# A change to a kernel

A Trainium2 kernel in Tile. Each change is traced through the code before it is run; then its result is given, and at the end why.

## The inputs

From the reference program:

~~~python
D_MODEL = 1024
BATCH = 1
SEQ = 512
DEPTH = 1
CHUNK = 64
Q_BLOCK = 128
ROPE_THETA = 500000.0
EPS = 1e-6
NEG = -1e30
MLA_HEADS = 8
MLA_Q_LORA = 384
MLA_KV_LORA = 256
MLA_NOPE = 64
MLA_ROPE = 32
MLA_V = 64
DSA_HEADS = 8
DSA_HEAD_DIM = 64
DSA_ROT = DSA_HEAD_DIM // 4
IDX_HEADS = 8
IDX_DIM = 64
IDX_ROT = IDX_DIM // 4
DSA_TOPK_MAX = 256
N_GROUPS = 8
EXPERTS_PER_GROUP = 4
N_EXPERTS = N_GROUPS * EXPERTS_PER_GROUP
EXPERT_FF = 256
TOPK_IN_GROUP = 2
IN_SIZES = (
    MLA_Q_LORA,
    MLA_KV_LORA,
    MLA_ROPE,
    DSA_HEADS * DSA_HEAD_DIM,
    DSA_HEADS * DSA_HEAD_DIM,
    DSA_HEADS * DSA_HEAD_DIM,
    IDX_HEADS * IDX_DIM,
    IDX_DIM,
    IDX_HEADS,
    D_MODEL,
    D_MODEL,
)
IN_WIDTH = sum(IN_SIZES)
DEPTH_2 = 2
HEAD_DIM = 128
ROT_DIM = HEAD_DIM // 4
DIL_PAIRS = ((128, 1), (512, 4), (2048, 16))
N_GROUPS_2 = len(DIL_PAIRS)
A_HEADS = D_MODEL // HEAD_DIM
A_WIDTH = A_HEADS * HEAD_DIM
A_QKV = N_GROUPS_2 * A_WIDTH
B_KEY = 128
B_VAL = 128
def setup_inputs(seed=0):
    out = dict(first_inputs(seed))
    for name, value in second_inputs(seed + 1).items():
        if name != "x":
            out[name + "_2"] = value
    return out
def setup_inputs(seed=0):
    import zlib
    import numpy as np
    out = dict(_drawn_inputs(seed))
    spreads = {}
    factors = {'mla_q_norm_g': 3.529,
     'mla_kv_norm_g': 2.89,
     'b_router_group': 4.009,
     'b_router_expert': 4.466,
     'q_gain_a_2': 8.0,
     'k_gain_a_2': 8.0,
     'mem_norm_gain_2': 8.0,
     'mem_q_gain_2': 8.0,
     'mem_k_gain_2': 8.0,
     'o_gain_b_2': 8.0}
    for name, (base, spread) in spreads.items():
        noise = np.random.default_rng([zlib.crc32(name.encode()), seed]).standard_normal(out[name].shape)
        drawn = base * np.exp(spread * noise) if base else spread * noise
        out[name] = __import__('jax').numpy.asarray(drawn.astype(out[name].dtype))
    for name, factor in factors.items():
        out[name] = (out[name] * factor).astype(out[name].dtype)
    return out
~~~

## The kernel

This version passes the check below. Parts that the changes do not touch are left out, as marked.

~~~python
import itertools
import math
from contextlib import ExitStack
import numpy as np
import concourse.bass as bass
import concourse.tile as tile
from concourse import mybir
from concourse.bass import ds
F32 = mybir.dt.float32
F32R = mybir.dt.float32r
BF = mybir.dt.bfloat16
I32 = mybir.dt.int32
U8 = mybir.dt.uint8
AF = mybir.ActivationFunctionType
OP = mybir.AluOpType
# ... lines 16 to 22 left out
NS = 64
def _units_k(w, kk):
    K, N = w.shape
    return np.ascontiguousarray(w.reshape(K // (128 * kk), kk, 128, N).transpose(0, 2, 1, 3))
def _units_n(w):
    K, N = w.shape
# ... lines 29 to 31 left out
def _rope_tables(n, half):
    inv = (THETA ** (-np.arange(half, dtype=np.float64) * 2.0 / (2 * half))).astype(np.float32)
    ang = (np.arange(n, dtype=np.float32)[:, None] * inv[None, :]).astype(np.float32).astype(np.float64)
# ... lines 35 to 37 left out
def _constants():
    c = {}
    c["ident"] = np.eye(128, dtype=np.float32)
# ... lines 41 to 45 left out
    c["iota"] = np.broadcast_to(np.arange(128, dtype=np.float32), (128, 128)).copy()
# ... lines 47 to 54 left out
    rows = np.concatenate([cosk.T, cosk.T, -sink.T, sink.T], 0) * sc
    tb[:64, 0] = sc
    tb[64:, 0] = rows
    tb[:64, 1] = rows
# ... lines 59 to 70 left out
    inv = (THETA ** (-np.arange(0, 32, 2, dtype=np.float64) / 32)).astype(np.float32)
# ... lines 72 to 78 left out
def layout(I):
# ... lines 80 to 108 left out
    wr = np.concatenate([f("w_router_group")[0], f("w_router_expert")[0]], 1)
    L["w_r"] = _units_k(wr, 8)[0]
# ... lines 111 to 127 left out
    for hp in range(4):
        hs = slice(2 * hp, 2 * hp + 2)
# ... lines 130 to 149 left out
    pos = f("positions_2")[0]
    L["pos"] = np.concatenate([pos.reshape(4, 128).T, pos.reshape(128, 4)], 1)
# ... lines 152 to 159 left out
    L["rows"] = np.concatenate([f("final_norm_g"),
                                f("q_gain_a_2")[0][:, :32].reshape(-1), f("k_gain_a_2")[0][:, :32].reshape(-1)])
    L.update(_constants())
    return {n: np.ascontiguousarray(a) for n, a in L.items()}
V_MIX, V_QN, V_KVN, V_A, V_B, V_MA, V_MB = 0, 8, 11, 13, 21, 29, 37
V_QG, V_KG, V_OG, V_MQ, V_MK, V_L0, V_L1, V_FFN, V_FIN = 45, 48, 51, 52, 54, 56, 64, 72, 80
N_VEC = 88
# ... lines 167 to 173 stand in the diff
        ap, name = self.plan[i]
        pool, tag, n = self.lanes[name][:3]
        if tag == "h":
            raw = [pool.tile([128, 512], F32, name="hraw", tag=tag, bufs=16) for _ in range(2)]
            for k in range(2):
                self.nc.sync.dma_start(raw[k], ap[:, k, :])
        else:
            raw = pool.tile([128] + list(ap.shape[1:]), F32, name=name + "raw", tag=tag, bufs=n)
            self.nc.sync.dma_start(raw, ap)
        self.raw.append(raw)
    def _split(self, i):
        nc, raw = self.nc, self.raw[i]
        pool, _, _, tag, n, every = self.lanes[self.plan[i][1]]
        self.raw[i] = None
        if not tag:
            self.done.append([raw[k] if isinstance(raw, list) else raw[:, k, :] for k in range(2)])
            return
        hi = pool.tile(list(raw.shape), F32R, name=tag + "hi", tag=tag + "hi", bufs=n)
        lo = pool.tile(list(raw.shape), F32R, name=tag + "lo", tag=tag + "lo", bufs=n)
        nc.scalar.activation(hi, raw, AF.Copy)
        self.count[tag] = self.count.get(tag, 0) + 1
        eng = nc.gpsimd if every and self.count[tag] % every == 0 else nc.vector
        eng.tensor_tensor(lo, raw, hi.bitcast(F32), OP.subtract)
        self.done.append((hi, lo))
    def _held(self, tag, upto):
        n = 0
        for j in range(self.pos, upto):
            _, raw, _, part, _, _ = self.lanes[self.plan[j][1]]
            n += raw == tag and (not part or j >= len(self.done))
            n += bool(part) and tag in (part + "hi", part + "lo")
        return n
    def advance(self):
        moved = True
        while moved:
            moved = False
            i, d = len(self.raw), len(self.done)
            if i < min(self.pos + self.ahead, len(self.plan)) and self.plan[i][1] in self.lanes:
                _, raw, raws, _, _, _ = self.lanes[self.plan[i][1]]
# ... lines 212 to 218 stand in the diff
                    moved = True
    def get(self):
        i = self.pos
        self.advance()
        self.pos += 1
        r = self.done[i]
        self.done[i] = None
        return r
    def rows(self, n):
        out = []
        for _ in range(n):
# ... lines 230 to 236 stand in the diff
BESIDE = ((0, 1), (1, 1))
BESIDE_B = (2, 1)
BEST = {3: 9, 2: 12, 1: 15}
FIRST = "mmmmmmmmmmmmxxxxhhh"
SHARES = ((48, dict(m=12, x=4, h=3, p=5, q=5, w=3, t=4)), (160, dict(m=12, x=4, h=3, p=5, q=5, w=3)),
          (176, dict(m=12, x=4, h=3)), (192, dict(m=12, h=3)))
MR = 12
def _dealt():
    out, due = list(FIRST), {}
    for end, shares in SHARES:
        total = sum(shares.values())
        while len(out) < end:
            for k, n in shares.items():
                due[k] = due.get(k, 0.0) + n / total
            k = max(shares, key=lambda z: due[z])
            due[k] -= 1.0
            out.append({"w": "v"}.get(k, k))
    return out
def build(tc, A, out, dbg=None):
# ... lines 256 to 258 left out
    V, S, G, T = nc.vector, nc.scalar, nc.gpsimd, nc.tensor
    cst = ctx.enter_context(tc.tile_pool(name="cst", bufs=1))
    wp = ctx.enter_context(tc.tile_pool(name="wp", bufs=1))
    xp = ctx.enter_context(tc.tile_pool(name="xp", bufs=1))
    ps = ctx.enter_context(tc.tile_pool(name="ps", bufs=1, space=PSUM))
    dr = ctx.enter_context(tc.tile_pool(name="dr", bufs=1, space=bass.MemoryType.DRAM))
# ... lines 265 to 270 left out
    def otp():
        return ps.tile([128, 512], F32, name="oT", tag="oT", bufs=1)
    def tap(name, ap, i=None):
        if name in dbg:
            d = dbg[name] if i is None else dbg[name][i]
            nc.sync.dma_start(d, ap)
    def load(pool, name, shape, dtype=F32):
        t = pool.tile(shape, dtype, name="c_" + name)
        nc.sync.dma_start(t, A[name])
        return t
    ident = load(cst, "ident", [128, 128])
# ... lines 282 to 284 left out
    def vec(c, n=1):
        return vecs[:, c:c + n]
    def rsq(pool, ss, n, name="rs", eps=None, ring=""):
        m = ss.shape[1]
        t = pool.tile([128, 4], F32, name=name + "a", tag="rsqa" + ring, bufs=2)
        r = pool.tile([128, 4], F32, name=name, tag="rsq" + ring, bufs=3)
        if eps is None:
            V.tensor_scalar(t[:, :m], ss, 1.0 / n, EPS, OP.mult, OP.add)
        elif eps.shape[1] == 1:
            V.tensor_scalar(t[:, :m], ss, 1.0 / n, eps, OP.mult, OP.add)
        else:
            V.scalar_tensor_tensor(t[:, :m], ss, 1.0 / n, eps, op0=OP.mult, op1=OP.add)
        G.tensor_tensor(r[:, :m], t[:, :m], mhalf[:, :m], OP.pow)
        return r
    def mm3(p, a, b, start, stop):
        T.matmul(p, a[0], b[0], start=start, stop=False)
        T.matmul(p, a[0], b[1], start=False, stop=False)
        T.matmul(p, a[1], b[0], start=False, stop=stop)
    def split(pool, src, tag, bufs, scale=None):
        n = src.shape[1]
        hi = pool.tile([128, n], F32R, name=tag + "h", tag=tag, bufs=bufs)
        lo = pool.tile([128, n], F32R, name=tag + "l", tag=tag, bufs=bufs)
        if scale is None:
            S.activation(hi, src, AF.Copy)
            V.tensor_tensor(lo, src, hi.bitcast(F32), OP.subtract)
        else:
            S.activation(hi, src, AF.Copy, scale=scale)
            V.scalar_tensor_tensor(lo, src, scale, hi.bitcast(F32), op0=OP.mult, op1=OP.subtract)
        return hi, lo
    def row_scale(pool, xs, n=1024):
        ss = pool.tile([128, 8], F32, name="ss", tag="ss", bufs=2)
        for c, x in enumerate(xs):
            junk = pool.tile([128, 1280], F32, name="junk", tag="PT", bufs=2)
            S.activation(junk[:, :n], x, AF.Square, accum_out=ss[:, c:c + 1])
        return rsq(pool, ss[:, :len(xs)], n)
    def transposed(xs, gain, pool, tag, bufs, nk=8, banks=(), tps=None, more=None, before=None):
        w = 128 * len(xs)
        tps = tps or [bank() for bank in banks]
        for c, x in enumerate(xs):
            if before:
                before(c)
            for k, tp in enumerate(tps):
                T.transpose(tp[:, c * 128:c * 128 + 128], x[:, k * 128:k * 128 + 128], ident)
        res = []
        for k in range(nk):
            if k < len(tps):
                tp = tps[k]
            else:
                tp = (more or tpp)()
                for c, x in enumerate(xs):
                    T.transpose(tp[:, c * 128:c * 128 + 128], x[:, k * 128:k * 128 + 128], ident)
# ... lines 336 to 341 left out
        V.scalar_tensor_tensor(t, t, EPS, t, op0=OP.mult, op1=OP.mult)
        return t
    def norm_tiles(pool, r, combed):
        R = memp.tile([128, 4], F32, name="R", tag="R", bufs=1)
        V.tensor_copy(R, r[:, :4])
        RB = memp.tile([128, 512], F32, name="RB", tag="RB", bufs=1)
        p = tpp()
        for c in range(4):
            T.matmul(p[:, c * 128:c * 128 + 128], R[:, c:c + 1].to_broadcast([128, 128]), ident, start=True, stop=True)
        S.activation(RB, p, AF.Copy)
        nrm.update(R=R, RB=RB, E=eps_of(R, "E"))
        if combed:
            RC = memp.tile([128, 4], F32, name="RC", tag="RC", bufs=1)
            for c in range(4):
                jk = pool.tile([128, 128], F32, name="hjk", tag="hjk", bufs=1)
                V.tensor_tensor_reduce(jk, RB[:, c::4], ident, 1.0, 0.0, OP.mult, OP.add, RC[:, c:c + 1])
            nrm.update(RC=RC, EC=eps_of(RC, "EC"))
    def run(c):
        return slice(c * 128, c * 128 + 128)
    def comb(c):
        return slice(c, None, 4)
    def memory_steps(ws, mT, consume, banks):
        p = [bank() for bank in banks]
        for u in range(4):
            w = ws.rows(1)
            for k in range(2):
                for c in range(2):
                    kk = 2 * u + k
                    mm3(p[c], tuple(z[:, run(c)] for z in mT[kk]), w[k], kk == 0, kk == 7)
                    if kk < 7:
# ... lines 372 to 375 left out
    def natural_wide(ws, hT, N, consume, banks):
        w = ws.rows(4)
        pp = [bank() for bank in banks]
        for k in range(8):
            for c in range(4):
                mm3(pp[c][:, :N], tuple(z[:, run(c)] for z in hT[k]), w[k], k == 0, k == 7)
        for c in range(4):
            consume(c, pp[c][:, :N])
    def natural_steps(ws, hT, N, consume, nunits=4, toks=run, banks=None):
        w = ws.rows(nunits)
        nk = len(w)
        for c in range(hT[0][0].shape[1] // 128):
# ... lines 388 to 395 left out
    def natural(*args, **kw):
        for _ in natural_steps(*args, **kw):
            pass
    def columns_steps(ws, hT, n, consume, nk=8):
        for j in range(n):
            hi, lo = ws.get()
            p = acc()
            w = hT[0][0].shape[1]
# ... lines 404 to 409 left out
    def columns(*args, **kw):
        for _ in columns_steps(*args, **kw):
# ... lines 412 to 417 left out
    def pump(steps, n=None):
        if n != 0:
            for i, _ in enumerate(steps):
                if i + 1 == n:
                    return
    def xtile(name):
        return xp.tile([128, 1024], F32, name=name, tag="xn", bufs=4)
    def rows_plan(ap):
        return [ap[i] for i in range(ap.shape[0])]
    plan1 = []
    for n in ("w_cq", "w_ckv", "w_qi"):
        plan1 += rows_plan(A[n])
    plan1 += rows_plan(A["w_uq"])[:4] + [A["w_uk"][0]] + rows_plan(A["w_uv"])
    plan1 += rows_plan(A["w_uq"])[4:] + [A["w_uk"][1]]
    for n in ("w_qb", "w_kb", "w_vb"):
        plan1 += rows_plan(A[n])
# ... lines 434 to 466 left out
    ws = Stream(nc, [(ap, "w") for ap in plan1 + kv0] + moe_u + plan2, ahead=3)
# ... lines 468 to 473 left out
    def softmax_tile(pool, pieces, W, tag, bufs=3):
# ... lines 475 to 481 left out
        S.activation(pt, pt, AF.Exp, bias=st[:, 0:1], scale=-1.0, accum_out=st[:, 2:3])
# ... lines 483 to 485 left out
    def swap_rope(pool, dst, src, tab, nh, half, eng, tag):
        a = pool.tile([128, nh, 2 * half], F32, name="ra", tag=tag + "a", bufs=1)
        b = pool.tile([128, nh, 2 * half], F32, name="rb", tag=tag + "b", bufs=1)
        bc = lambda ap: ap[:, None, :].to_broadcast([128, nh, ap.shape[1]])
# ... lines 490 to 493 left out
    def outproj(yT, xs, view, after=None):
# ... lines 495 to 497 left out
        for n in range(2):
            pp = [acc(), acc(), scp(), scp()]
            for u in range(nk // 2):
                hi, lo = ws.get()
                for c in range(4):
                    for k in range(2):
                        kk = 2 * u + k
# ... lines 505 to 575 left out
    def head_norm(pool, p, nh, tag, bufs, eps=None, ring=""):
# ... lines 577 to 585 left out
    memp = ctx.enter_context(tc.tile_pool(name="memp", bufs=1))
    hp_ = ctx.enter_context(tc.tile_pool(name="hp", bufs=1))
    c1 = ExitStack()
    ph = c1.enter_context(tc.tile_pool(name="ph1", bufs=1, reuse_waits="tile"))
    def chunk(tag, bufs, dtype=F32, pool=None, shape=None):
        return (pool or ph).tile(shape or [128, 512], dtype, name=tag, tag=tag, bufs=bufs)
# ... lines 592 to 596 left out
        ws.ahead = ahead
        ws.advance()
    ws.ahead = 8
# ... lines 600 to 603 left out
    R, RB = nrm["R"], nrm["RB"]
# ... lines 605 to 652 left out
    def rope_heads(c, p, nh, scale, tag, bufs, dup=False):
# ... lines 654 to 663 left out
    natural(ws, hT, 320, use_ckv, banks=(scp, otp, acc, acc))
# ... lines 665 to 677 left out
        for pr in range(4):
# ... lines 679 to 725 left out
    done = set()
    def bests(at, anchor):
        for i in (3, 2, 1):
            if BEST[i] <= at and i not in done and mbs[i] is not None:
                done.add(i)
# ... lines 731 to 733 left out
    def use_uv(c, p):
        t = chunk("v", 4)
        S.activation(t, p, AF.Copy, scale=0.5)
        va_.append(t)
    def attention_steps(prs, lhs, rhs, masks, vt, otag, obufs, res, beside):
        tiles = [(pr, i) for pr in prs for i in range(4)]
        col = [0, 512, 896, 1152]
        pts, oT, PT = {}, {}, {}
        def scores(pr, i):
            W = 128 * (i + 1)
            pp = [scp(), scp()] if beside else [None, None]
            for s in range(2):
                pp[s] = pp[s] or scp()
                a, b = lhs(2 * pr + s), rhs(2 * pr + s)
                T.matmul(pp[s][:, :W], a[:, i * 128:i * 128 + 128], b[:, :W], start=True, stop=True)
                if not beside:
                    pts[pr, s, i] = softmax_tile(ph, [(pp[s][:, :W], masks(i, W), 0)], W, "1", 4)
                    yield
            if beside:
                for s in range(2):
                    pts[pr, s, i] = softmax_tile(ph, [(pp[s][:, :W], masks(i, W), 0)], W, "1", 4)
                    yield
        def turn(pr, s, i):
            if i == 0:
                PT[pr, s] = ph.tile([128, 1280], F32, name="PT", tag="PT", bufs=2)
            pt = pts.pop((pr, s, i))
            tp = tpp()
            for j in range(i + 1):
                T.transpose(tp[:, j * 128:j * 128 + 128], pt[:, j * 128:j * 128 + 128], ident)
            for j in range(i + 1):
                q0 = col[j] + (i - j) * 128
                nc.any.tensor_copy(PT[pr, s][:, q0:q0 + 128], tp[:, j * 128:j * 128 + 128])
        def values(pr):
            o = otp()
            for j in range(4):
                w = 512 - 128 * j
                for s in range(2):
                    T.matmul(o[64 * s:64 * s + 64, j * 128:512],
                             vt[j][:, (2 * pr + s) * 64:(2 * pr + s) * 64 + 64], PT[pr, s][:, col[j]:col[j] + w],
                             start=j == 0, stop=j == 3)
            res.append(split(ph, o, otag, obufs))
        for n in range(len(tiles) + 1):
            if n < len(tiles):
                yield from scores(*tiles[n])
            if n:
                pr, i = tiles[n - 1]
                if i == 0 and n > 1:
                    values(pr - 1)
                    yield
                for s in range(2):
                    turn(pr, s, i)
# ... lines 785 to 791 left out
    def half_steps(hh):
        yield from columns_steps(ws, cqT, 4, lambda j, p: use_uq(4 * hh + j, p), nk=3)
        uk = ws.rows(1)
        for pr in (2 * hh, 2 * hh + 1):
            p = acc()
            for k in range(2):
                z0 = (pr % 2) * 128
# ... lines 799 to 801 left out
            for h in (2 * pr, 2 * pr + 1):
                t = chunk("k", 5)
                a, b = (slice(0, 64), slice(64, 128)) if h % 2 == 0 else (slice(64, 128), slice(0, 64))
                nc.any.tensor_copy(t[a], p[a])
                G.tensor_copy(t[b], kpeT[b])
# ... lines 807 to 809 left out
    pump(half_steps(0))
    natural(ws, ckvT, 512, use_uv, nunits=1)
# ... lines 812 to 814 left out
    with tc.manual_schedule(engines={mybir.EngineType.PE}):
        for n, _ in enumerate(att):
            pump(index, INDEX[n % 2])
            pump(fill, BESIDE[n >= 36][n % 2])
            bests(n // 4, last["softmax"])
        pump(fill)
    bests(99, last["softmax"])
    qbT = heads_T(qbn, "q", 5)
    kbT = roped_block(R, "k", 5)
    vb_, Rv = [], scaled(0.5)
    def use_vb(c, p):
        t = chunk("v", 4)
        S.activation(t, p, AF.Copy, scale=Rv[:, c:c + 1])
# ... lines 828 to 831 left out
    def part_a():
        for j in range(8):
            hi, lo = ws.get()
# ... lines 835 to 839 left out
            th = chunk("P1", 4)
            V.tensor_tensor(th, p, RB, OP.mult)
            S.activation(th, th, AF.Tanh, scale=0.5)
            yield
            hi, lo = ws.get()
# ... lines 845 to 852 left out
            V.scalar_tensor_tensor(t, th, 1.0, p, op0=OP.add, op1=OP.mult)
# ... lines 854 to 858 left out
    with tc.manual_schedule(engines={mybir.EngineType.PE}):
        for n, _ in enumerate(att):
            pump(fill, BESIDE_B[n % 2])
        pump(fill)
    def use_gb(j, p):
        t = chunk("o", 8)
        V.tensor_tensor(t, p, RB, OP.mult)
        S.activation(t, t, AF.Tanh, scale=0.5)
# ... lines 867 to 869 left out
    for j in range(8):
        hi, lo = ws.get()
# ... lines 872 to 874 left out
        V.scalar_tensor_tensor(sgb[j], sgb[j], 1.0, p, op0=OP.add, op1=OP.mult)
# ... lines 876 to 880 left out
    mo = c2.enter_context(tc.tile_pool(name="mo", bufs=1, reuse_waits="tile"))
    ws.lane("m", mo, "mraw", MR)
    ws.lane("h", hp_, "h", 3)
    ws.lane("t", mo, "mT", 4)
    ws.ahead = 45
    def bcast_row(pool, off, n, name, tag=None, bufs=1):
        t = pool.tile([128, n], F32, name=name, tag=tag or name, bufs=bufs)
        r = A["rows"]
        nc.sync.dma_start(t, bass.AP(tensor=r.tensor, offset=r.offset + off, ap=[[0, 128], [1, n]]))
        return t
    def hchunk(name, dtype=F32, shape=None):
        return hp_.tile(shape or [128, 512], dtype, name=name, tag="h", bufs=16)
    def big(name, tag, bufs):
        return mo.tile([128, 1024], F32, name=name, tag=tag, bufs=bufs)
    def kv_tiles():
        return (memp.tile([128, 1024], F32, name="kmT", tag="km", bufs=1),
                memp.tile([128, 1024], F32, name="vm", tag="vm", bufs=1))
    mT = mem_prep(mo)
    x1 = [xtile("x1") for _ in range(4)]
    xgs = [big("xg%d" % j, "xg%d" % j, 1) for j in range(2)]
# ... lines 901 to 912 stand in the diff
    nc.sync.dma_start(iota, A["iota"])
    trif = mo.tile([128, 512], F32, name="trif", tag="mkn", bufs=2)[:, :128]
    nc.sync.dma_start(trif, A["tri"])
    tri = mo.tile([128, 128], BF, name="tri")
# ... lines 917 to 922 stand in the diff
        return after
    x1v = x1d.rearrange("(c p) d -> c p d", p=128)
    sqh = square_half(mo, lambda: mo.tile([128, 512], F32, name="sqj", tag="mkn", bufs=2))
    x1T = []
    def x1_transpose(k):
        tp = tpp()
        for cc in range(4):
            T.transpose(tp[:, cc * 128:cc * 128 + 128], x1[cc][:, k * 128:k * 128 + 128], ident)
        if k >= 4:
            t = hchunk("x1T")
        elif k % 2 == 0:
            x1T2.append(memp.tile([128, 1024], F32, name="x1T", tag=("km", "vm")[len(x1T2)], bufs=1))
# ... lines 935 to 941 left out
        x1T.append(t)
# ... lines 943 to 950 left out
    outproj(yT, x1, xv, after_x1)
    if dbg.get("stop") == 1:
        for c in range(4):
            tap("x1", x1[c], c)
        c2.close()
        ctx.close()
        return
# ... lines 958 to 970 stand in the diff
    x1_transpose(5)
    pump(kv, ROUTER[0])
    x1_transpose(6)
    pump(kv, ROUTER[1])
# ... lines 975 to 999 stand in the diff
    gl, el = L[:, :, 0:8], L[:, :, 8:40]
    def first_max(src, n, name):
        m = small([4], name + "m")
        V.tensor_reduce(m, src, AX.X, OP.max)
        e = small([4, n], name + "e")
        V.tensor_tensor(e, src, bc(m[:, :, None], [4, n]), OP.is_equal)
        rev = bc(revi[:, None, :n] if n == 8 else revi[:, None, 4:8], [4, n])
        V.tensor_tensor(e, e, rev, OP.mult)
        f = small([4], name + "f")
# ... lines 1009 to 1025 stand in the diff
    ing = small([4, 4], "ing")
    V.tensor_reduce(ing, pe.rearrange("p c g e -> p c e g"), AX.X, OP.add)
    m1, o1 = first_max(ing, 4, "t")
# ... lines 1029 to 1039 stand in the diff
            T.matmul(ppos[:, i * 32:i * 32 + 32], tri if j == i else ones, both[:, j, :], start=j == 0, stop=j == i)
    for j in range(4):
        T.matmul(ppos[:, 128:160], ones, both[:, j, :], start=j == 0, stop=j == 3)
    pump(kv, ROUTER[5])
    t432 = small([4, 32], "t432")
    pos = []
    for z in range(2):
# ... lines 1047 to 1054 stand in the diff
        for v in range(2 * NS, 512, NS):
            V.tensor_scalar(b, src, v - 0.5, None, OP.is_ge)
            V.tensor_tensor(a, a, b, OP.add)
        return a
    zero8 = small([16], "zero8")
    V.memset(zero8, 0.0)
    def counts():
        n32 = steps(cntm, 32, "nx")
        nx = small([16], "nxp")
        V.tensor_reduce(nx, n32.rearrange("p (g e) -> p g e", e=2), AX.X, OP.max)
# ... lines 1065 to 1068 left out
        V.tensor_tensor(ofs, ofs, nx, OP.subtract)
        return nx, ofs, next_i
    def top_weights():
        ex = small([4, 8], "ex")
        V.tensor_tensor(ex, gl, bc(gm[:, :, None], [4, 8]), OP.subtract)
        S.activation(ex, ex, AF.Exp)
        wgp = small([4], "wgp")
        V.tensor_reduce(wgp, ex, AX.X, OP.add)
        V.reciprocal(wgp, wgp)
        e2 = small([4], "e2")
        V.tensor_tensor(e2, m2, m1, OP.subtract)
        S.activation(e2, e2, AF.Exp)
        rs = small([4], "rs2")
        V.tensor_scalar(rs, e2, 2.0, 2.0, OP.mult, OP.add)
        V.reciprocal(rs, rs)
# ... lines 1084 to 1103 stand in the diff
            pr = pos[z]
            if shift is not None:
# ... lines 1106 to 1113 stand in the diff
        p = otp()
        for h in range(2):
            for z in range(2):
                for i in range(4):
                    T.matmul(p[h * NS:h * NS + NS, :16 * n], R[z][:, i, :],
                             pay[z][:, i].rearrange("p (g e) n -> p e g n", e=2)[:, h],
                             start=z + i == 0, stop=z == 1 and i == 3)
        t = small([16, n], name, tag="slott%d" % n)
        V.tensor_copy(t, p[:, :16 * n].rearrange("p (g n) -> p g n", g=16))
        return t
    def slot_rows(t, n, name):
        f = small([n], name + "f")
        V.scalar_tensor_tensor(f, t[:, :, 0], 128.0, t[:, :, 1], op0=OP.mult, op1=OP.add)
        ix, ox = small([n], name + "i", I32), small([n], name + "o", I32)
        e = small([n], name + "e")
        V.tensor_scalar(e, f, 1.0, 4096.0, OP.is_lt, OP.mult)
        V.scalar_tensor_tensor(f, f, -128.0, e, op0=OP.add, op1=OP.add)
        V.tensor_copy(ox, f)
        V.tensor_scalar(e, f, 511.5, -512.0, OP.is_ge, OP.mult)
        V.tensor_tensor(ix, f, e, OP.add)
# ... lines 1134 to 1155 stand in the diff
            for k in range(4):
                T.transpose(tp[:, k * 128:k * 128 + 128], xg[:, (4 * q + k) * 128:(4 * q + k) * 128 + 128], ident)
            t = hchunk("xgt")
            V.tensor_tensor(t.rearrange("p (k n) -> p k n", k=4), tp.rearrange("p (k n) -> p k n", k=4),
                            vec(V_FFN + 4 * q, 4)[:, :, None].to_broadcast([128, 4, 128]), OP.mult)
            res += [t[:, k * 128:k * 128 + 128] for k in range(4)]
        return res
    sides = [slice(NS * e, NS * e + NS) for e in range(2)]
    def gate_up(get, X, p, us):
        for u in us:
            w = [get(), get()]
# ... lines 1167 to 1175 stand in the diff
    def turned(th):
        tp = tpp()
        for k in range(2):
            T.transpose(tp[:, k * 128:k * 128 + 128], th[:, k * 128:k * 128 + 128], ident)
        t = hchunk("hid")[:, :256]
        S.activation(t, tp[:, :256], AF.Copy)
        return t
    def down(get, t, ox):
        y = big("y", "y", 2)
        for n in range(2):
            w = [get(), get()]
            p = scp()
            for k in range(2):
                for e, z in enumerate(sides):
                    T.matmul(p[z], t[:, k * 128 + NS * e:k * 128 + NS * e + NS], w[e][k], start=k == 0, stop=k == 1)
            if n:
                V.tensor_copy(y[:, 512:], p)
            else:
                S.activation(y[:, :512], p, AF.Copy)
        nc.gpsimd.indirect_dma_start(out=yd, out_offset=bass.IndirectOffsetOnAxis(ap=ox, axis=0),
# ... lines 1196 to 1222 stand in the diff
        if j < 15:
            Xg = Xnext or Xg
            pg = acc() if j >= 0 else pg
            gate_up(ws.get, Xg, pg, range(3))
        if j < 14:
            Xnext = tokens(j + 2)
        if j >= 0:
            t = turned(th)
        if j < 15:
            gate_up(ws.get, Xg, pg, range(3, 4))
        if j >= 0:
            down(ws.get, t, odx[:, j:j + 1])
        if j == 0:
            pump(kv)
        if j == 14 and not dbg.get("noif"):
            nv = nc.values_load(next_i[0:1, 0:1], min_val=0, max_val=14)
    order.close()
    x2 = [xtile("x2") for _ in range(4)]
    for c in range(4):
        nc.sync.dma_start(x2[c], x1v[c])
    def extra(e):
# ... lines 1244 to 1250 left out
        V.tensor_tensor(u8, t8, iota[:, :16], OP.mult)
        V.tensor_reduce(gf[:, 0:1], u8, AX.X, OP.add)
        V.tensor_tensor(u8, t8, ofs, OP.mult)
        V.tensor_reduce(gf[:, 1:2], u8, AX.X, OP.add)
        gi = small([1], "xi", I32)
        V.tensor_copy(gi, gf[:, 0:1])
        sh = small([1], "xs")
        V.tensor_scalar(sh, gf[:, 1:2], -float(NS), float(NS * (e + 1)), OP.mult, OP.add)
        R = slot_ranks(sh[:, 0:1], "x")
        def of_pair(pay, n, name):
            t = slot_table(R, pay, n, name)
            V.tensor_tensor(t, t, t8[:, :, None].to_broadcast([128, 16, n]), OP.mult)
# ... lines 1263 to 1272 stand in the diff
            nc.sync.dma_start(raw, A["w_moe"][ds(gr, 1), u[0]].rearrange("a p (k n) -> p (a k) n", k=2))
            u[0] += 1
# ... lines 1275 to 1281 stand in the diff
            more.enter_context(tc.If(nv > e))
            extra(e)
        more.close()
    gF = bcast_row(mo, 0, 1024, "gF", "mraw", MR)
    a12, r12 = small([2, 4], "a12"), small([2, 4], "r12")
    s3, s4 = small([4], "s3"), small([4], "s4")
    ws.ahead = 8
    ms = []
    ET = mybir.EngineType
    with tc.manual_schedule(engines={ET.PE, ET.Activation, ET.DVE, ET.Pool}):
        kmB = [mo.tile([128, 512], F32, name="kmB", tag="mraw", bufs=MR) for _ in range(2)]
        ms, ms2 = ([big("m", "mraw", MR) for c in range(4)] for _ in range(2))
# ... lines 1294 to 1296 left out
        pump(vB_steps)
        kv = mem_k(1, mT, mo, lambda j: kmB[j])
        tps = [bank() for bank in (scp, scp, scp, otp, tpp, tpp)]
        def add_experts(c):
            pump(kv, AFTER[c])
# ... lines 1302 to 1304 left out
            S.activation(ms[c], x2[c], AF.Square, accum_out=s3[:, c:c + 1])
        hT = transposed(x2, gFA, hp_, "h", 16, tps=tps, more=scp, before=add_experts)
        for c in range(4):
            m = ms[c]
            (G if c < 1 else V).tensor_tensor(m, x2[c], gF, OP.mult)
            S.activation(m, m, AF.Square, accum_out=s4[:, c:c + 1])
        V.tensor_scalar(a12[:, 1], s3, 1.0 / 1024, EPS, OP.mult, OP.add)
        V.tensor_scalar(a12[:, 0], s4, 1.0 / 1024, None, OP.mult)
        V.scalar_tensor_tensor(a12[:, 0], a12[:, 1], EPS, a12[:, 0], op0=OP.mult, op1=OP.add)
        G.tensor_tensor(r12, a12, mhalf.rearrange("p (a c) -> p a c", a=2), OP.pow)
        pump(kv, AFTER[4])
    norm_tiles(mo, r12[:, 0], True)
    pump(kv)
# ... lines 1318 to 1323 left out
    if dbg.get("stop") == 2:
# ... lines 1325 to 1329 left out
    pa = c3.enter_context(tc.tile_pool(name="pa", bufs=1, reuse_waits="tile"))
    ATT = 128 ** -0.5
    posi = pa.tile([128, 8], I32, name="posi")
    nc.sync.dma_start(posi, A["pos"])
# ... lines 1334 to 1340 left out
    V.tensor_tensor(ang, bc(posf[:, :, None], [8, 16]), bc(invf[:, None, :], [8, 16]), OP.mult)
# ... lines 1342 to 1351 left out
    for shift, add in ((0.25, math.pi / 2), (0.0, 0.0)):
        kk, rr = tmp[:, 1], tmp[:, 2 + len(sc_)]
        V.tensor_scalar(kk, ang, 1 / two_pi, shift, OP.mult, OP.add)
        V.tensor_scalar(kk, kk, magic, None, OP.add)
        V.tensor_scalar(kk, kk, -magic, None, OP.add)
        cur = ang
        for v in parts:
            V.scalar_tensor_tensor(rr, kk, -v, cur, op0=OP.mult, op1=OP.add)
# ... lines 1360 to 1365 left out
    nc.sync.dma_start(grow[:, :192], bass.AP(tensor=A["rows"].tensor, offset=A["rows"].offset + 1024, ap=[[0, 128], [1, 192]]))
    rtab = pa.tile([128, 4, 3, 2, 2, 32], F32, name="rtab")
    for qk in range(2):
        s0 = -ATT if qk == 0 else 1.0
        for g in range(3):
            gr = grow[:, (3 * qk + g) * 32:(3 * qk + g) * 32 + 32]
            g1, g2 = gr[:, 0:16], gr[:, 16:32]
            cz = slice(0, 4) if g == 0 else slice(4, 8)
            for lo, gg in ((0, g1), (16, g2)):
                V.scalar_tensor_tensor(rtab[:, :, g, qk, 0, lo:lo + 16], cosA[:, cz], s0,
                                       bc(gg[:, None, :], [4, 16]), op0=OP.mult, op1=OP.mult)
            for lo, gg, s in ((0, g2, -s0), (16, g1, s0)):
                V.scalar_tensor_tensor(rtab[:, :, g, qk, 1, lo:lo + 16], sinA[:, cz], s,
                                       bc(gg[:, None, :], [4, 16]), op0=OP.mult, op1=OP.mult)
    gv = pa.tile([128, 6], F32, name="gv")
    V.tensor_scalar(gv[:, 0:3], vec(V_QG, 3), -ATT, None, OP.mult)
    V.tensor_copy(gv[:, 3:6], vec(V_KG, 3))
    V.memset(gv[0:32, :], 1.0)
    maska = pa.tile([128, 4, 512], BF, name="maska")
    for c in range(4):
        mt = pa.tile([128, 512], F32, name="mt", tag="nat", bufs=5)
        nc.sync.dma_start(mt, A["maska"][:, c, :])
        G.tensor_copy(maska[:, c, :], mt)
    def qk_block(g):
        nat = []
        def use(c, p):
# ... lines 1392 to 1396 left out
            w = lambda ap, n: ap[:, :, None, :].to_broadcast([128, 2, 2, n])
            G.tensor_tensor(a, v[:, :, :, 0:32], w(tb[:, :, 0, :], 32), OP.mult)
            G.tensor_tensor(b[:, :, :, 0:16], v[:, :, :, 16:32], w(tb[:, :, 1, 0:16], 16), OP.mult)
            G.tensor_tensor(b[:, :, :, 16:32], v[:, :, :, 0:16], w(tb[:, :, 1, 16:32], 16), OP.mult)
            G.tensor_tensor(v[:, :, :, 0:32], a, b, OP.add)
            nat.append(t)
        natural(ws, hT, 512, use, toks=comb if g else run)
        res = []
        for j in range(4):
            tp = tpp()
            for c in range(4):
                T.transpose(tp[:, c * 128:c * 128 + 128], nat[c][:, j * 128:j * 128 + 128], ident)
            t = pa.tile([128, 512], F32, name="qk", tag="qk", bufs=12)
            S.activation(t, tp, AF.Copy, scale=gv[:, 3 * (j // 2) + g:3 * (j // 2) + g + 1])
            res.append(t)
        return res
    def v_block(pool, tag, bufs, toks=run, banks=None):
        res = []
        def use(c, p):
            t = pool.tile([128, 512], F32, name="v", tag=tag, bufs=bufs)
            nc.any.tensor_scalar(t, p, nrm["RC" if toks is comb else "R"][:, c:c + 1], None, OP.mult)
            res.append(t)
        natural(ws, hT, 512, use, toks=toks, banks=banks)
        return res
    def gate_block(pool, p, onpool):
        g, th = (pool.tile([128, 512], F32, name="gt", tag="gt", bufs=3) for _ in range(2))
        if onpool:
            S.activation(g, p, AF.Copy)
            G.tensor_tensor(g, g, nrm["RB"], OP.mult)
        else:
            V.tensor_tensor(g, p, nrm["RB"], OP.mult)
        S.activation(th, g, AF.Tanh, scale=0.5)
        V.scalar_tensor_tensor(g, th, 1.0, g, op0=OP.add, op1=OP.mult)
        return g
    def gates(pool, n):
        res = []
        columns(ws, hT, n, lambda j, p: res.append(gate_block(pool, p, pool is not pa)))
# ... lines 1434 to 1447 left out
    def attend_A(h, qk, v):
        s = h % 2
        vs = slice((h % 4) * 128, (h % 4) * 128 + 128)
        oT = otp()
        PT0 = pa.tile([128, 2, 512], F32, name="PT0", tag="PT0", bufs=2)
        q0, k0 = qk[0][s], qk[0][2 + s]
        for c in range(4):
            cs = slice(c * 128, c * 128 + 128)
# ... lines 1456 to 1462 left out
            pt = softmax_tile(pa, [(p, maska[:, c, :], 0)], 512, "A")
            tp = tpp()
            for j in range(4):
                T.transpose(tp[:, j * 128:j * 128 + 128], pt[:, j * 128:j * 128 + 128], ident)
            nc.any.tensor_copy(PT0[:, :, cs], tp[:, :256].rearrange("p (x a) -> p x a", x=2))
            PT = pa.tile([128, 256], F32, name="PT", tag="PT12", bufs=2)
# ... lines 1469 to 1477 left out
    def gated(pool, oT, g2, scale=0.5, combed=False):
# ... lines 1479 to 1483 left out
        V.scalar_tensor_tensor(d, a, scale, b, op0=OP.mult, op1=OP.mult)
# ... lines 1485 to 1490 left out
    def mem_attend(pool, l, kv, y, qbufs, pbufs, nat=None):
# ... lines 1492 to 1504 left out
        for h in range(4):
            oT = otp()
            for c2_ in range(2):
# ... lines 1508 to 1516 left out
                for c in range(2):
                    S.activation(pt[:, c, :], p3[:, c, :], AF.Exp, bias=st[:, c:c + 1], scale=-1.0,
                                 accum_out=st[:, 2 + c:3 + c])
# ... lines 1520 to 1527 left out
                PT = pool.tile([128, 2, 512], F32R, name="PTm", tag="PT0", bufs=2)
# ... lines 1529 to 1556 left out
    ss = pa.tile([128, 8], F32, name="ss5")
# ... lines 1558 to 1571 left out
    pb = c4.enter_context(tc.tile_pool(name="pb", bufs=1, reuse_waits="tile"))
# ... lines 1573 to 1628 left out
        at = atf[h % 2]
# ... lines 1630 to 1671 left out
        q, k, tot, at = gla[h]["q"], gla[h]["k"], gla[h]["tot"], atf[h % 2]
# ... lines 1673 to 1697 left out
        on = head_norm(pb, o, 4, "nat", 2, nrm["E"])
        for _ in range(3):
# ... lines 1700 to 1718 left out
    with tc.manual_schedule(engines={mybir.EngineType.PE}):
# ... lines 1720 to 1734 left out
        for _ in tail:
# ... lines 1736 to 1750 left out
    arrays, A = {}, {}
    for name, a in layout(inputs).items():
        arrays["in_" + name] = a
        A[name] = nc.dram_tensor("in_" + name, a.shape, mybir.dt.from_np(a.dtype), kind="ExternalInput").ap()
# ... lines 1755 to 1759 left out
~~~

## The check

Each version is built for the chip and then run in the instruction-level simulator with its race detector on. The run must end, and the outputs must be finite and agree with the reference within bounds. A version can fail by a data race, a semaphore race, a deadlock, NaN or inf, wrong values, a read of memory that it has not written, or a refusal by the build. The simulator fills memory that was never written with NaN and refuses most reads of bytes that still belong to an earlier tile. Tile gives a tile its slot at its first write; tiles of one tag take their slots in the order in which the code first writes them, while other ready work may be reordered; a deadlock over slots is found when the kernel is built. The race detector takes semaphore waits and drains, with what follows from them, as order. Queue order serves between TensorE's matmuls and transposes, except in the row-tile case below; on another engine it does not order a compute instruction's write after an earlier compute instruction's read, whatever the distance. It also counts as data races, when nothing orders them, two engines on one PSUM bank and 32-partition quadrant, reads included; two matmuls from different row tiles of one tiling mode into one bank and quadrant; and two Pool instructions in which different Q7 cores both read or both write the same 16 partitions, the cores being counted from each operand's start partition. A wait on an engine's compute instruction covers its earlier compute instructions. Most reads of SBUF or PSUM bytes last written under another tensor's name are refused, padding included.

## Change 1, to the kernel above

~~~diff
--- before.py
+++ after.py
@@ -167,7 +167,7 @@
 class Stream:
     def __init__(self, nc, plan, ahead):
         self.nc, self.plan, self.ahead = nc, plan, ahead
-        self.lanes, self.count, self.raw, self.done, self.pos = {}, {}, [], [], 0
+        self.lanes, self.count, self.raw, self.done, self.pos, self.upto = {}, {}, [], [], 0, None
     def lane(self, name, pool, raw, raws, part=None, parts=0, pool_every=0):
         self.lanes[name] = (pool, raw, raws, part, parts, pool_every)
     def _load(self, i):
@@ -212,7 +212,7 @@
                 if self._held(raw, i) < raws:
                     self._load(i)
                     moved = True
-            if not moved and d < i:
+            if not moved and d < i and (self.upto is None or d < self.upto):
                 _, _, _, part, parts, _ = self.lanes[self.plan[d][1]]
                 if not part or max(self._held(part + "hi", d), self._held(part + "lo", d)) < parts:
                     self._split(d)
@@ -230,7 +230,7 @@
             hi, lo = self.get()
             out += [(hi[:, k, :], lo[:, k, :]) for k in range(hi.shape[1])]
         return out
-ROUTER = (1, 1, 1, 2, 4, 4, 8)
+ROUTER = (1, 1, 1, 2, 8, 6)
 AFTER = (5, 3, 3, 3, 1)
 FILL = (4, 4, 4, 3, 3, 3, 3)
 INDEX = (1, 0)
@@ -901,12 +901,9 @@
     for t in xgs:
         G.memset(t, 0.0)
     ss = mo.tile([128, 8], F32, name="ss2")
-    wr = big("wr", "y", 2)[:, :512].rearrange("p (k n) -> p k n", k=8)
-    G.memset(wr, 0.0)
-    nc.sync.dma_start(wr[:, :, :40], A["w_r"])
-    V.tensor_tensor(wr, wr, vec(V_FFN, 8)[:, :, None].to_broadcast([128, 8, 64]), OP.mult)
-    ident2 = mo.tile([128, 40], F32, name="ident2")
-    V.tensor_tensor(ident2, ident[:, :40], ident[:, 64:104], OP.add)
+    wr = big("wr", "y", 2)[:, :320].rearrange("p (k n) -> p k n", k=8)
+    nc.sync.dma_start(wr, A["w_r"])
+    V.tensor_tensor(wr, wr, vec(V_FFN, 8)[:, :, None].to_broadcast([128, 8, 40]), OP.mult)
     br = mo.tile([128, 40], F32, name="br")
     nc.sync.dma_start(br, bass.AP(tensor=A["b_r"].tensor, offset=A["b_r"].offset, ap=[[0, 128], [1, 40]]))
     iota = mo.tile([128, 128], F32, name="iota")
@@ -917,6 +914,21 @@
     G.tensor_copy(tri, trif)
     ones = mo.tile([128, 128], BF, name="ones")
     G.memset(ones, 1.0)
+    def small(shape, name, dtype=F32, tag=None, rows=128):
+        return mo.tile([rows] + shape, dtype, name=name, tag=tag or name)
+    def bc(ap, shape):
+        return ap.to_broadcast([128] + shape)
+    basei = [small([4, 5], "basei%d" % z, BF) for z in range(2)]
+    for z in range(2):
+        for i in range(4):
+            V.memset(basei[z][:, i, 0:1], float(4 * z + i + 1))
+    iop = small([1], "iop")
+    junkp = mo.tile([128, 512], F32, name="junkp", tag="mkn", bufs=2)[:, :128]
+    V.scalar_tensor_tensor(junkp, ident, 1.0, iota, op0=OP.mult, op1=OP.mult, accum_out=iop)
+    for z in range(2):
+        V.tensor_copy(basei[z][:, :, 1], iop.to_broadcast([128, 4]))
+    revi = small([8], "revi")
+    V.tensor_scalar(revi, iota[:, :8], -1.0, 8.0, OP.mult, OP.add)
     def square_half(pool, junk):
         def after(c, n, t):
             S.activation(junk(), t, AF.Square, accum_out=ss[:, 2 * c + n:2 * c + n + 1])
@@ -958,13 +970,20 @@
     kvA = kv_tiles()
     half_of = lambda t: lambda j: t[:, 512 * j:512 * j + 512]
     kv = itertools.chain(mem_v(mT, half_of(kvA[1]), (scp, scp)), mem_k(0, mT, mo, half_of(kvA[0]), (scp, scp)))
+    def half_sums(pool):
+        s4 = pool.tile([128, 4], F32, name="ss4_", tag="ss4_")
+        s2 = ss.rearrange("p (c n) -> p c n", n=2)
+        V.tensor_tensor(s4, s2[:, :, 0], s2[:, :, 1], OP.add)
+        return s4
     order = ExitStack()
-    order.enter_context(tc.manual_schedule(engines={mybir.EngineType.PE}))
-    plT = otp()
+    order.enter_context(tc.manual_schedule(engines={mybir.EngineType.PE, mybir.EngineType.DVE}))
+    pl = otp()
     def logits(k):
         for kk in (k, k + 1):
-            q = slice(64 * (kk % 2), 64 * (kk % 2) + 64)
-            T.matmul(plT[q], wr[:, kk, :], x1T[kk], start=kk < 2, stop=kk > 5)
+            for c in range(4):
+                T.matmul(pl[:, c * 40:c * 40 + 40], x1T[kk][:, run(c)], wr[:, kk, :], start=kk + c == 0,
+                         stop=kk == 7 and c == 3)
+    ws.upto = len(plan1) + 5
     logits(0)
     logits(2)
     x1_transpose(4)
@@ -975,25 +994,19 @@
     x1_transpose(7)
     logits(4)
     pump(kv, ROUTER[2])
+    r = rsq(mo, half_sums(mo), 1024)
     logits(6)
-    lT = mo.tile([128, 512], F32, name="lT", tag="mkn", bufs=2)
-    V.tensor_copy(lT, plT)
+    def three(dst, src, n):
+        for z in range(3):
+            V.tensor_copy(dst[:, :, n * z:n * z + n], src)
+            if z < 2:
+                V.tensor_tensor(src, src, dst[:, :, n * z:n * z + n], OP.subtract)
+    r1 = small([4, 1], "r1")
+    V.tensor_copy(r1[:, :, 0], r[:, :4])
+    three(basei[0][:, :, 2:5], r1, 1)
+    V.tensor_copy(basei[1][:, :, 2:5], basei[0][:, :, 2:5])
     pump(kv, ROUTER[3])
-    pl = otp()
-    for c in range(4):
-        T.matmul(pl[:, c * 40:c * 40 + 40], lT[:, c * 128:c * 128 + 128], ident2, start=True, stop=True)
-    pump(kv, ROUTER[4])
-    def half_sums(pool):
-        s4 = pool.tile([128, 4], F32, name="ss4_", tag="ss4_")
-        s2 = ss.rearrange("p (c n) -> p c n", n=2)
-        V.tensor_tensor(s4, s2[:, :, 0], s2[:, :, 1], OP.add)
-        return s4
-    r = rsq(mo, half_sums(mo), 1024)
     ws.lane("x", xp, "xn", 4)
-    def small(shape, name, dtype=F32, tag=None, rows=128):
-        return mo.tile([rows] + shape, dtype, name=name, tag=tag or name)
-    def bc(ap, shape):
-        return ap.to_broadcast([128] + shape)
     L = small([4, 40], "lg")
     V.tensor_tensor(L, pl[:, :160].rearrange("p (c n) -> p c n", c=4), bc(r[:, :4, None], [4, 40]), OP.mult)
     V.tensor_tensor(L, L, bc(br[:, None, :], [4, 40]), OP.add)
@@ -1009,17 +1022,6 @@
         V.tensor_reduce(f, e, AX.X, OP.max)
         V.tensor_tensor(e, rev, bc(f[:, :, None], [4, n]), OP.is_equal)
         return m, e
-    basei = [small([4, 5], "basei%d" % z, BF) for z in range(2)]
-    for z in range(2):
-        for i in range(4):
-            V.memset(basei[z][:, i, 0:1], float(4 * z + i + 1))
-    iop = small([1], "iop")
-    junkp = mo.tile([128, 512], F32, name="junkp", tag="mkn", bufs=2)[:, :128]
-    V.scalar_tensor_tensor(junkp, ident, 1.0, iota, op0=OP.mult, op1=OP.mult, accum_out=iop)
-    for z in range(2):
-        V.tensor_copy(basei[z][:, :, 1], iop.to_broadcast([128, 4]))
-    revi = small([8], "revi")
-    V.tensor_scalar(revi, iota[:, :8], -1.0, 8.0, OP.mult, OP.add)
     gm, oh = first_max(gl, 8, "g")
     pe = small([4, 8, 4], "pe")
     V.tensor_tensor(pe, el.rearrange("p c (g e) -> p c g e", e=4), bc(oh[:, :, :, None], [4, 8, 4]), OP.mult)
@@ -1029,11 +1031,18 @@
     V.scalar_tensor_tensor(ing, o1, -HUGE, ing, op0=OP.mult, op1=OP.add)
     m2, o2 = first_max(ing, 4, "u")
     sel = [small([4, 8, 4], "sel%d" % z, BF) for z in range(2)]
+    flat = [z.rearrange("p c g e -> p c (g e)") for z in sel]
+    def payload(base, z, n, name):
+        p = small([4, 32, n], name, BF)
+        G.tensor_tensor(p, bc(base[:, :, None, :], [4, 32, n]), bc(flat[z][:, :, :, None], [4, 32, n]), OP.mult)
+        return p
+    payi = []
     for z, o in enumerate((o1, o2)):
         V.tensor_tensor(sel[z], bc(oh[:, :, :, None], [4, 8, 4]), bc(o[:, :, None, :], [4, 8, 4]), OP.mult)
+        payi.append(payload(basei[z], z, 5, "payi%d" % z))
     both = small([4, 32], "both", BF)
-    flat = [z.rearrange("p c g e -> p c (g e)") for z in sel]
     V.tensor_tensor(both, flat[0], flat[1], OP.add)
+    pump(kv, ROUTER[4])
     ppos = otp()
     for i in range(4):
         for j in range(i + 1):
@@ -1047,8 +1056,6 @@
         V.tensor_tensor(t432, flat[z], ppos[:, :128].rearrange("p (c n) -> p c n", c=4), OP.mult)
         pos.append(small([4], "pos%d" % z))
         V.tensor_reduce(pos[z], t432, AX.X, OP.add)
-    cntm = small([32], "cntm")
-    V.tensor_scalar(cntm, ppos[:, 128:160], -1.0, None, OP.add)
     def steps(src, n, name):
         a, b = small([n], name + "a"), small([n], name + "b")
         V.tensor_scalar(a, src, NS - 0.5, None, OP.is_ge)
@@ -1084,20 +1091,6 @@
         V.tensor_tensor(wgp, wgp, rs, OP.mult)
         V.tensor_tensor(e2, e2, wgp, OP.mult)
         return wgp, e2
-    def three(dst, src, n):
-        for z in range(3):
-            V.tensor_copy(dst[:, :, n * z:n * z + n], src)
-            if z < 2:
-                V.tensor_tensor(src, src, dst[:, :, n * z:n * z + n], OP.subtract)
-    def payload(base, z, n, name):
-        p = small([4, 32, n], name, BF)
-        V.tensor_tensor(p, bc(base[:, :, None, :], [4, 32, n]), bc(flat[z][:, :, :, None], [4, 32, n]), OP.mult)
-        return p
-    r1 = small([4, 1], "r1")
-    V.tensor_copy(r1[:, :, 0], r[:, :4])
-    three(basei[0][:, :, 2:5], r1, 1)
-    V.tensor_copy(basei[1][:, :, 2:5], basei[0][:, :, 2:5])
-    payi = [payload(basei[z], z, 5, "payi%d" % z) for z in range(2)]
     def slot_ranks(shift, name):
         res = []
         for z in range(2):
@@ -1106,8 +1099,7 @@
                 pr = small([4], name + "r")
                 V.tensor_scalar(pr, pos[z], shift, None, OP.subtract)
             R = small([4, NS], name + "R", BF, "slotR%d" % z)
-            for i in range(4):
-                V.tensor_scalar(R[:, i, :], iota[:, :NS], pr[:, i:i + 1], None, OP.is_equal)
+            V.tensor_tensor(R, bc(iota[:, None, :NS], [4, NS]), bc(pr[:, :, None], [4, NS]), OP.is_equal)
             res.append(R)
         return res
     def slot_table(R, pay, n, name):
@@ -1134,22 +1126,26 @@
         w = small([n], name + "w")
         V.tensor_tensor(w, t[:, :, 4], t[:, :, 3], OP.add)
         V.tensor_tensor(w, w, t[:, :, 2], OP.add)
+        V.tensor_scalar(w, w, 0.5, None, OP.mult)
         return ix, ox, w
-    def slot_weights(t, n, name):
+    def slot_weights(t, hr, n, name):
         w = small([n], name)
         V.tensor_tensor(w, t[:, :, 2], t[:, :, 1], OP.add)
         V.tensor_tensor(w, w, t[:, :, 0], OP.add)
+        for _ in range(2):
+            V.scalar_tensor_tensor(w, hr, 2.0, w, op0=OP.mult, op1=OP.mult)
         return w
     ranks = slot_ranks(None, "s0")
+    cntm = small([32], "cntm")
+    V.tensor_scalar(cntm, ppos[:, 128:160], -1.0, None, OP.add)
     idx, odx, rw = slot_rows(slot_table(ranks, payi, 5, "ti"), 16, "v0")
-    pump(kv, ROUTER[6])
     order.close()
-    def gather_tokens(j, ix, rms):
+    ws.upto = None
+    def gather_tokens(j, ix):
         xg = xgs[j % 2]
         nc.gpsimd.indirect_dma_start(out=xg, out_offset=None, in_=x1d,
                                      in_offset=bass.IndirectOffsetOnAxis(ap=ix, axis=0),
                                      bounds_check=511, oob_is_err=False)
-        V.tensor_scalar(xg, xg, rms, None, OP.mult)
         res = []
         for q in range(2):
             tp = tpp()
@@ -1167,9 +1163,9 @@
             for k in range(2):
                 for e, z in enumerate(sides):
                     T.matmul(p[z], X[2 * u + k][:, z], w[e][k], start=u + k == 0, stop=u + k == 4)
-    def hidden(p, w):
+    def hidden(p, hr, w):
         th = hchunk("th")[:, :256]
-        S.activation(th, p[:, :256], AF.Tanh, scale=0.5)
+        S.activation(th, p[:, :256], AF.Tanh, scale=hr)
         V.scalar_tensor_tensor(th, th, 1.0, p[:, :256], op0=OP.add, op1=OP.mult)
         V.scalar_tensor_tensor(th, th, w, p[:, 256:], op0=OP.mult, op1=OP.mult)
         return th
@@ -1196,27 +1192,27 @@
                                      in_=y, in_offset=None, bounds_check=1023, oob_is_err=False)
     gFA = small([8], "gFA")
     V.tensor_tensor(gFA, vec(V_FIN, 8), vec(V_A, 8), OP.mult)
-    Xg = gather_tokens(0, idx[:, 0:1], rw[:, 0:1])
+    Xg = gather_tokens(0, idx[:, 0:1])
     pump(kv, 32 - sum(ROUTER))
     basew = [small([4, 3], "basew%d" % z, BF) for z in range(2)]
     payw = []
     for z, w in enumerate(top_weights()):
         three(basew[z], w[:, :, None], 1)
         payw.append(payload(basew[z], z, 3, "payw%d" % z))
-    cw = slot_weights(slot_table(ranks, payw, 3, "tw"), 16, "cw")
+    cw = slot_weights(slot_table(ranks, payw, 3, "tw"), rw, 16, "cw")
     nx, ofs, next_i = counts()
     def store_v(c, p):
         t = mo.tile([128, 512], F32, name="vm", tag="mkn", bufs=2)
         S.activation(t, p, AF.Copy)
         nc.sync.dma_start(kvd[:, 1024 + 512 * c:1536 + 512 * c], t)
     def tokens(j):
-        return gather_tokens(j, idx[:, j:j + 1], rw[:, j:j + 1])
+        return gather_tokens(j, idx[:, j:j + 1])
     order = ExitStack()
     order.enter_context(tc.manual_schedule(engines={mybir.EngineType.PE}))
     pg, Xnext = acc(), None
     for j in range(-1, 16):
         if j >= 0:
-            th = hidden(pg, cw[:, j:j + 1])
+            th = hidden(pg, rw[:, j:j + 1], cw[:, j:j + 1])
         if j == 8:
             mT = mem_load(mo)
             vB_steps = memory_steps(ws, mT, store_v, (scp, otp))
@@ -1263,10 +1259,10 @@
             u = small([1, n], name + "u", tag="xu%d" % n)
             V.tensor_reduce(u[:, 0, :], t.rearrange("p g n -> p n g"), AX.X, OP.add)
             return u
-        ix, ox, rms = slot_rows(of_pair(payi, 5, "xit"), 1, "ey")
-        w = slot_weights(of_pair(payw, 3, "xwt"), 1, "eyw")
+        ix, ox, hr = slot_rows(of_pair(payi, 5, "xit"), 1, "ey")
+        w = slot_weights(of_pair(payw, 3, "xwt"), hr, 1, "eyw")
         gr = nc.values_load(gi[0:1, 0:1], engines=[mybir.EngineType.SP], min_val=0, max_val=15)
-        X = gather_tokens(e, ix, rms)
+        X = gather_tokens(e, ix)
         u = [0]
         def get():
             raw = mo.tile([128, 2, 512], F32, name="mraw", tag="mraw", bufs=MR)
@@ -1275,7 +1271,7 @@
             return [raw[:, k, :] for k in range(2)]
         p = acc()
         gate_up(get, X, p, range(4))
-        down(get, turned(hidden(p, w[:, 0:1])), ox)
+        down(get, turned(hidden(p, hr[:, 0:1], w[:, 0:1])), ox)
     if not dbg.get("noif"):
         more = ExitStack()
         for e in range(14):
~~~

### Trace

1. Hunks in order.
- `Stream` gets `upto`, and `advance` splits only while `d < self.upto`. `ROUTER` goes from 7 entries (sum 21) to 6 (sum 19).
- `wr` becomes `[128, 8, 40]` in tag "y" with no memset, and `ident2` goes.
- `small`, `bc`, `basei`, `iop`, `junkp` (tag "mkn") and `revi` move up.
- `half_sums` moves up. DVE joins PE in the manual schedule. `pl = otp()` is accumulated directly and `lT` goes.
- `three`, `r1` and the `basei` fill move before `L`, and `rsq` moves before `logits(6)`.
- `payload` moves up and to Pool. `cntm` moves behind `ranks`. The rank compares become one instruction.
- `rw` is halved, `slot_weights` takes `hr`, `gather_tokens` loses its scaling, and `hidden` takes `hr`. `extra` is edited to match.

2. `upto`: can `get` index a `done` entry that was never appended? `get` runs `advance`, then `r = self.done[i]`. With `ws.upto = len(plan1) + 5`, offsets 0 to 4 of `kv0` may be split. The pumps before `ws.upto = None` are `ROUTER[0..5]`, cumulatively 1, 2, 3, 5, 13, 19. `memory_steps` has four units of two `k` by two `c`, with something done at `kk < 7`. That gives 14 yields if one falls there, and the constant `32 - sum(ROUTER)` suits 16 steps for each of two passes. The yields themselves are left out. Unit 0 is then fetched at step 1, unit 1 at 5, unit 2 at 9, unit 3 at 13 and unit 4 at 17. Step 19 is still inside unit 4, and unit 5 would come at 21. Five units against a limit of five fits exactly, given 16 steps a pass.

3. Does a stopped split block loads for ever? Units from 5 on keep their raw slots through `j >= len(self.done)`, so loading can stall behind them. `ws.upto = None` precedes `pump(kv, 32 - sum(ROUTER))`, and the next `get` resumes splits and frees them. `m` raws stay outside `done` meanwhile, but `gate_up(ws.get, ...)` comes after the reset. This costs delay only.

4. `ROUTER` indices: `pump(kv, ROUTER[4])` now stands before `ppos`, the unchanged line uses `ROUTER[5]`, and the `ROUTER[6]` call is deleted. All indices are below 6.

5. `wr`: `w_r` comes from `_units_k(wr, 8)[0]`, with 8 + 32 = 40 columns, so `[128, 8, 40]`. The view `[:, :320]` split by k=8 is `[128, 8, 40]`. The DMA fills every byte that the multiply and the matmuls read, so dropping the memset leaves no unwritten column.

6. `pl` accumulation. Trip kk=0, c=0 has `start=kk + c == 0` true. The output has 128 partitions, so by the Trainium skill's PSUM page the bits of the whole bank clear in all four quadrants. kk=0, c=1 writes columns 40:80 without start; the bits there are clear, so it overwrites. The same holds for 80:120 and 120:160. kk=1, c=0 finds bits set and adds. kk=7, c=3 carries stop. No second start falls in this bank; the transposes between go to `tpp` banks. This is the idiom of one start per bank with disjoint columns. The lhsT `x1T[kk][:, run(c)]` is 128x128 and the rhs 128x40, giving tokens on partitions, the layout that `L` reads. All are full row tiles, so no row-tile conflict arises.

7. The single `oT` slot: `pl` is last read by `L`'s first multiply, before `ppos = otp()`. `ppos` is read by the `t432` multiplies and now by `cntm`. `cntm` is written before `slot_table(ranks, payi, ...)` calls `otp()`. Had it stood one line lower, in-order DVE and the slot would form a cycle; as written it does not. The printed `kv` uses `(scp, scp)`, not `otp`.

8. DVE in program order: can it wait on something later? The splits are the main risk. `_held` counts from `self.pos`, and `advance` runs in `get` before `pos` moves. Units below `pos` have had all their matmuls emitted by then, since `memory_steps` uses a unit before fetching the next. For its slot a `lo` write therefore waits only for earlier PE work. `r` needs the Squares of `after_x1` and the Pool power, neither of which needs later DVE work. `three` needs `r` and `basei`. `L` needs `logits(6)`, which PE reaches after earlier evacuations. The kvA tiles share tags "km" and "vm" with the first `x1T` tiles; their readers `logits(0)` and `logits(2)` are emitted before step 1, and the first consume comes near step 15. Every printed edge points backwards. Which engine consumes inside `mem_v` is left out.

9. "mkn" has 2 slots: `trif`, `junkp`, then the `sqj` tiles. `trif` is read by `G.tensor_copy(tri, trif)`, and `junkp` has no reader. Both free in time. `iota` is loaded before `junkp` and `revi`.

10. `basei`: column 0 by memset, 1 from `iop`, 2:5 by `three` and the copy, all before `payload(basei[z], z, 5, ...)`. All five are written. `three` consumes `r1`, a copy, so `r` stays intact for `L`. `flat[z]` is a view made before its write, but each payload call follows the write of `sel[z]`.

11. Pool `payload`: all operands are SBUF, bf16, start partition 0, with three free dimensions of 4, 32, n. Products are base times 0 or 1, exact in bf16. Each core keeps its own 16 partitions, so no cross-core access appears. Tile waits order DVE, Pool, PE.

12. Ranks: `iota[:, None, :NS]` and `pr[:, :, None]` both broadcast to `[128, 4, 64]`, matching R. R[t, i, s] = (s == pr[t, i]), as in the old loop. With a shift, `pr` is `small([4])`, same shape.

13. Arithmetic. Raw gate g' and up u' are g/r and u/r. `hr` = r/2, so Tanh with scale hr gives tanh(g/2). `slot_weights` multiplies by 2·hr twice: w·r². Then (tanh+1)·g'·w·r²·u' = (tanh+1)·g·u·w. `top_weights` already holds the half in `rs`. This agrees. In `extra`, `hr` and `w` are both `[128, 1]`, also consistent. A `[P,1]` scale is legal for ScalarE.

14. Empty slots: table zero gives f = -128 + 4096 = 3968 and ix = 3456, beyond 511, so xg keeps zeros from `G.memset(t, 0.0)` or older x1 rows. These are finite; `hr` = 0 and w = 0 make the product 0, and ox 3968 is beyond 1023. No NaN enters.

15. Removed waits: the in-place scaling of xg stood between DMA and transpose. The transposes now depend on the DMA directly, and the next gather into that xg on their reads. `rw` persists to j = 15 in its own tag. SBUF change: `ident2` goes and no big tile is added.

16. Weighing. No fault follows from the printed lines. The riskiest new access is `self.done[i]` under `upto`, closed by 19 steps reaching only unit 4. After it comes in-order DVE against the one `oT` slot, closed by `cntm` standing before `slot_table`. Residual doubt lies in the left-out consumers under the DVE schedule. The forecast is a pass.

Verdict before the run: it passes the check (chance of passing: 82 in 100).

### Result

The version deadlocked.

~~~text
DeadlockException: Deadlock detected!
Tile eyw_6194 (needed by I-6195, InstTensorTensor from kernel.py::1133) is waiting for a slot of tag 'eyw' (without tag= or offset=, a tile's tag is its name) of pool 'mo' (bufs=1); all of that tag's slots are held by eyw_6168.
If the tiles on a line above must be live at the same time, raise bufs= for their tag or give some of them another tag.
  line 1752, in kernel: with tile.TileContext(nc, schedule_with_timeline_sim=True) as tc:
~~~

## Trying a fix

Line 1133 is the first `V.tensor_tensor(w, t[:, :, 2], ...)` of `slot_weights`; its tile eyw_6194 waits for the one slot of tag 'eyw', held by eyw_6168. In `extra`, `slot_rows(..., 1, "ey")` names its weight `name + "w"`, which is "eyw", and returns it as `hr`; `slot_weights(..., hr, 1, "eyw")` takes the same tag. Before the change, `gather_tokens` read the first tile and could run ahead of the second's first write. The new `V.scalar_tensor_tensor(w, hr, 2.0, w, ...)` reads the first after that write, and `hidden` reads both, so the slot can never be freed. The added `hr` operand set it off. A repair has to keep both tiles live. A name of its own does so at the single colliding call; `bufs` in `small` would touch every small tile. The main path uses "v0w" and "cw", which differ.

~~~diff
--- before.py
+++ after.py
@@ -1261,5 +1261,5 @@
             return u
         ix, ox, hr = slot_rows(of_pair(payi, 5, "xit"), 1, "ey")
-        w = slot_weights(of_pair(payw, 3, "xwt"), hr, 1, "eyw")
+        w = slot_weights(of_pair(payw, 3, "xwt"), hr, 1, "eycw")
         gr = nc.values_load(gi[0:1, 0:1], engines=[mybir.EngineType.SP], min_val=0, max_val=15)
         X = gather_tokens(e, ix)
~~~

With tag "eycw" the weight's first write no longer waits for `hr`, and `hr` keeps "eyw" until its last read in `hidden`. The cost is one more [128, 1] tile in `mo`, while the change already removed the 40-column `ident2`. No printed name equals the new one. The build stopped before any simulation, so a later slot fault, a race or wrong values could still show; the arithmetic and the single start into `pl` look sound, so a pass is expected. Chance of passing: 84 in 100.

The patched version passed the check.

The pass confirms that the shared tag was the fault and that nothing behind it failed the check; the patched version was not run on a chip. The patch cures the fault, gives up no part of the change, and costs one more `[128, 1]` tile in `mo`. A rename inside `slot_rows` would have served as well. The forecast's "No printed name equals the new one" holds, though lines of `extra` are left out.

## Why change 1 failed

The rule that decides the case: a tile's name is its tag where none is given, and tiles of one tag share its slots, here one. An older tile may then have no reader that depends on the newer tile's first write.

Before the change the last reader of the older tile was `V.tensor_scalar(xg, xg, rms, None, OP.mult)` in `gather_tokens`. It did not depend on the weights, and DVE was not under manual schedule there, so it could be issued first. With the new operand the cycle stands on every schedule.

On a chip. The build stops while the instructions are being ordered, so no program exists and nothing reaches a chip.

The trace in hindsight. Step 13 went wrong. It closed `extra` with "`hr` and `w` are both `[128, 1]`, also consistent", which checks shapes and assumes that the two are separate storage.

Step 15 followed the lifetime of `rw` for the main path only. It never asked the same of the tile in `extra`. It also listed the scaling of `xg` as a removed wait between DMA and transpose, but missed that this line had been the independent last reader of the tile.

Step 16 therefore ranked the wrong risks and forecast a pass. The slot cycles weighed in steps 7 and 8 concerned "oT" and DVE order, not this tag. The 16-step count in step 2 also rests on an inference from `32 - sum(ROUTER)`, since the yields are not printed; the patched version's pass shows that no `get` ran past the split units.

To carry over. When a change makes a helper read an older tile while writing its own, expand the tags of both at every call, including names built by concatenation. If they share a tag, the tile whose slot the newer one takes (with `bufs=1`, the one just before it) must have no use that depends on the newer one's first write.
